# A change to a kernel

A Trainium2 kernel in raw Bass. Each change is traced through the code before it is run; then its result is given, and at the end why.

## The inputs

From the reference program:

~~~python
D_MODEL = 1024
BATCH = 1
SEQ = 1024
DEPTH = 2
DEC_BATCH = 8
DEC_SEQ = 16
PAST_LEN = 256
CHUNK = 64
QBLOCK = 128
N_GROUPS = 4
GROUP_W = D_MODEL // N_GROUPS
MIX_W = N_GROUPS * GROUP_W
EPS = 1e-6
MLA_H = 4
MLA_DN = 64
MLA_DR = 32
MLA_DV = GROUP_W // MLA_H
MLA_R = 128
ROPE_THETA = 10000.0
DIFF_H = 4
DIFF_DH = GROUP_W // (2 * DIFF_H)
SGU_H = 4
SGU_CHUNK = 128
SGU_DC = GROUP_W // SGU_H
GDN_H = 4
GDN_DK = GROUP_W // GDN_H
GDN_DV = GROUP_W // GDN_H
GDN_CONV = 4
GDN_CHUNK = 64
D_FF = 2816
FFN_CONV = 3
T5_BUCKETS = 32
T5_MAX_DIST = 128
IN_COLS = (MLA_H * (MLA_DN + MLA_DR), MLA_R, MLA_DR,
           2 * DIFF_H * DIFF_DH, 2 * DIFF_H * DIFF_DH, 2 * DIFF_H * DIFF_DH,
           GROUP_W, GROUP_W,
           3 * GROUP_W, GROUP_W, GDN_H, GDN_H)
D_IN = sum(IN_COLS)
kernel_name = 'hybrid_streaming_encoder_step'
~~~

The reference program's inputs, by name, type and shape:

~~~text
x_prompt: float32 [1, 1024, 1024]
x_sample: float32 [8, 16, 1024]
cache_mla_latent: float32 [2, 8, 256, 128]
cache_mla_krope: float32 [2, 8, 256, 32]
cache_diff_k: float32 [2, 8, 256, 4, 2, 32]
cache_diff_v: float32 [2, 8, 256, 4, 64]
state_gdn_conv: float32 [2, 8, 3, 768]
state_gdn_s: float32 [2, 8, 4, 64, 64]
state_ffn_conv: float32 [2, 8, 2, 5632]
t5_table: float32 [32, 4]
final_g: float32 [1024]
norm1_g: float32 [2, 1024]
w_in: float32 [2, 1024, 2856]
mla_lat_g: float32 [2, 128]
mla_w_uk: float32 [2, 128, 4, 64]
mla_w_uv: float32 [2, 128, 4, 64]
diff_lam_q1: float32 [2, 32]
diff_lam_k1: float32 [2, 32]
diff_lam_q2: float32 [2, 32]
diff_lam_k2: float32 [2, 32]
diff_sub_g: float32 [2, 64]
sgu_ln_g: float32 [2, 256]
sgu_ln_b: float32 [2, 256]
sgu_w: float32 [2, 4, 128, 128]
sgu_b: float32 [2, 4, 128]
gdn_conv_w: float32 [2, 4, 768]
gdn_a_log: float32 [2, 4]
gdn_dt_bias: float32 [2, 4]
gdn_norm_g: float32 [2, 64]
w_out: float32 [2, 1024, 1024]
norm2_g: float32 [2, 1024]
ffn_w_up: float32 [2, 1024, 5632]
ffn_conv_w: float32 [2, 3, 5632]
ffn_w_down: float32 [2, 2816, 1024]
~~~

## The kernel

This version passes the check below. Parts that the changes do not touch are left out, as marked.

~~~python
from contextlib import ExitStack, contextmanager
import concourse.bass as bass
from concourse import mybir
F32 = mybir.dt.float32
F32R = mybir.dt.float32r
ALU = mybir.AluOpType
ACT = mybir.ActivationFunctionType
AX_X = mybir.AxisListType.X
P = 128
DEPTH = 2
D_MODEL, SEQ, DEC_BATCH, DEC_SEQ, PAST = 1024, 1024, 8, 16, 256
SAMPLE = DEC_BATCH * DEC_SEQ
TOK = SEQ + SAMPLE
KD = D_MODEL // P
TT = TOK // P
PT_TILES = SEQ // P
NB, BLK = 3, TOK // 3
HEADS, HD = 4, 64
# ... lines 19 to 67 left out
    tiles, ups = [], 0
# ... lines 69 to 78 left out
def build(nc, d):
    top = ExitStack()
    with top:
# ... lines 82 to 85 left out
        def at(name, shape, byte, dtype=F32):
            used[name] = used.get(name, 0) + 1
            size = 4
            for n in shape[1:]:
                size *= n
            byte = int(byte)
            assert byte % 32 == 0 and byte + size <= 4 * slab, (name, byte, size)
            return nc.alloc_sbuf_tensor_at(name if used[name] == 1 else f"{name}_{used[name]}", shape, dtype,
                                           offset=base + byte)
        def R(rows, more=0):
            return 49152 + int(rows * ROW) // 32 * 32 + more
# ... lines 97 to 146 left out
        PS = top.enter_context(nc.psum_tensor("PS", [P, 8, 512], F32))
        keep_names = ("w_in0", "w_in1", "w_hi", "w_lo", "x_moved", "kept_out", "out_done", "y_moved", "split_kept0", "split_kept1", "states_out")
        lsem = [top.enter_context(nc.semaphore(n)) for n in keep_names]
        w_loaded, (w_hid, w_lod, x_moved, kept_out, out_done, y_moved, kept0, kept1, states_out) = lsem[0:2], lsem[2:]
        def C(name):
            return cst[:, CC[name][0]:CC[name][1]]
# ... lines 153 to 157 left out
        def K8(name, rows, a=0, b=None):
# ... lines 159 to 171 left out
        def stage(*names):
            with ExitStack() as st:
                sems = [st.enter_context(nc.semaphore(n)) for n in names]
# ... lines 175 to 252 left out
        def bank(n, b, r=P):
# ... lines 254 to 360 left out
        def mla_stage(l):
# ... lines 362 to 368 left out
            with stage("mla_aux", "prod_ready", "freed_a", "freed_v", "lat_sq_ready", "lat_sum", "lat_ready", "kr_ready",
# ... lines 370 to 419 left out
                def _(act):
# ... lines 421 to 432 left out
                    for n in (0, 1):
                        for b in range(NB):
                            act.wait_ge(ready, (QN + n) * NB + b + 1)
                            for e in range(2):
                                ins = act.mul(qT[0:64, 2 * n + e, b * BLK:(b + 1) * BLK],
# ... lines 438 to 446 left out
                def _(dve):
# ... lines 448 to 474 left out
                    for b in range(NB):
# ... lines 476 to 479 left out
                        for hh in range(HEADS):
                            ins = dve.tensor_tensor(qT[64:96, hh, b * BLK:(b + 1) * BLK],
# ... lines 482 to 502 left out
        def diff_stage(l, bias_p):
            halves = at("split_rows", [P, 2, 2, TOK], R(24), F32R)
# ... lines 505 to 508 left out
            with stage("prod_ready", "freed_a", "dv_ready", "dv_freed", "lam_link", "lam_exp", "lam_dot", "bias_in",
# ... lines 510 to 612 left out
                def _(dve):
# ... lines 614 to 646 left out
                    for n in range(DIFF_TILES):
# ... lines 648 to 650 left out
                        for b in range(NB):
                            cols = slice(b * BLK, (b + 1) * BLK)
                            dve.wait_ge(fa, place[n, b] + 1)
                            dve.tensor_copy(halves[:, n % 2, 0, cols], src[:, cols]).then_inc(high, 1)
                            dve.wait_ge(high, n * NB + b + 1)
                            ins = dve.tensor_tensor(halves[:, n % 2, 1, cols], src[:, cols],
                                                    halves[:, n % 2, 0, cols].bitcast(F32), ALU.subtract)
                        ins.then_inc(split, 1)
# ... lines 659 to 664 left out
        def expand_stage(kT, val, lat_s):
            with stage("wide_ready", "wide_freed", "turned") as (block, (wready, wfreed, tready)):
                @block.tensor
                def _(pe):
# ... lines 669 to 677 left out
                    pe.transpose(PS[:, 6, 0:P], latT[:, SM], C("ident")).then_inc(tready, 1)
# ... lines 679 to 706 left out
        def prompt_attention(block, sems, comps, q_of, k_of, v_of, Pb, PTb, stat, bias, o_out, minus_lam=None):
            s_ready, max_done, p_done, r_ready, p_scaled, w_ready, pt_ready, pt_done, av_done, o_done, lnk = sems
            units = [(i, hh) for i in range(PT_TILES) for hh in range(HEADS)]
            U = len(units)
            def S(v, c):
# ... lines 712 to 717 left out
            def _(pe):
# ... lines 719 to 737 left out
                def values(v):
                    i, hh = units[v]
                    pe.wait_ge(pt_done, v + 1)
                    if hh == 0 and i >= 2:
                        pe.wait_ge(o_done, i - 1)
# ... lines 743 to 755 left out
            def _(dve):
# ... lines 757 to 769 left out
                for v in range(U):
# ... lines 771 to 780 left out
                    if comps == 2:
                        dve.wait_ge(p_scaled, v + 1)
                        dve.scalar_tensor_tensor(out=Pb[:, v % 2, 0, 0:n], in0=Pb[:, v % 2, 1, 0:n],
                                                 scalar=stat[:, 2, v, 1:2], in1=Pb[:, v % 2, 0, 0:n],
                                                 op0=ALU.mult, op1=ALU.add).then_inc(w_ready, 1)
# ... lines 786 to 790 left out
            def _(act):
                def copy_turned(v):
# ... lines 793 to 796 left out
                    act.copy(PTb[:, v % 2, 0:P * (i + 1)], PTP[:, 0:P * (i + 1)]).then_inc(pt_done, 1)
                def copy_out(i):
                    act.wait_ge(av_done, HEADS * (i + 1))
                    act.copy(o_out[:, :, i * P:(i + 1) * P],
                             PS[:, 6 + i % 2, 0:256].rearrange("p (t q) -> p t q", t=2)).then_inc(o_done, 1)
                for v in range(U):
                    i, hh = units[v]
                    n = P * (i + 1)
                    for c in range(comps):
# ... lines 806 to 808 left out
                        act.activation(Pb[:, v % 2, c, 0:n], S(v, c)[:, 0:n], ACT.Exp, bias=stat[:, 0, v, c:c + 1],
# ... lines 810 to 818 left out
                copy_out(PT_TILES - 1)
        class GdnStart:
            SEMS = ("zeroed", "s0_in", "moved", "decay_ready")
            LAG = 3
            MASKS = ("ident", "tri64", "neg64", "tri16", "neg16")
# ... lines 824 to 838 stand in the diff
                sp.wait_ge(self.zeroed, 1)
                for r in range(2):
                    rows = slice(64 * r, 64 * r + 64)
                    sp.dma_start(self.Sb[rows, :, :, 64 * r:64 * r + 64], d["c_gs"][l, rows]).then_inc(self.s0_in, 16)
                sp.wait_ge(self.moved, 32)
                sp.wait_ge(self.s0_in, 32)
            def decays(self, pe):
                cols8 = PS[:, 3, 384:384 + 8 * TT].rearrange("p (t c) -> p t c", c=8)
                for lo, hi, tri, blk in ((0, PT_TILES, "tri64", "blk64"), (PT_TILES, TT, "tri16", "blk16")):
                    pe.matmul(cols8[:, lo:hi, 0:4], C(tri), gd[:, lo:hi, :], start=True, stop=True)
                    mm = pe.matmul(cols8[:, lo:hi, 4:8], C(blk), gd[:, lo:hi, :], start=True, stop=True)
                mm.then_inc(self.decay_ready, 1)
            def columns(self, dve, link):
                for e, name in enumerate(self.MASKS):
                    for c in range(2):
                        ch = slice(64 * c, 64 * c + 64)
                        dve.tensor_copy(self.near[ch, e, :], C(name)[ch, ch])
                dve.memset(self.vn[:, :], 0.0)
                dve.memset(self.S[:, :, :, :], 0.0)
# ... lines 858 to 860 left out
        def head_norm_stage(parts, div, eps, prepare=None, sums_of=None, load=None, start=None):
# ... lines 862 to 866 left out
            col = at("head_col", [P, TT, 8], R(28))
            eps_c = at("head_eps", [P, TT, 8], R(28, 288))
            with stage("sq_ready", "sum_ready", "back_ready", "norm_done", "head_link", "recip_done", "root_done",
# ... lines 870 to 897 left out
                def _(act):
# ... lines 899 to 907 left out
                    def root(b):
# ... lines 909 to 914 left out
                        act.copy(inv[0:rows, b, :], PS[0:rows, 3, 0:BLK]).then_inc(row_done, 1)
# ... lines 916 to 949 left out
                def _(dve):
# ... lines 951 to 969 left out
                    def apply(b):
                        for n, (src, scale, gate) in enumerate(parts):
                            u = b * tiles + n
                            dve.wait_ge(back_ready, u + 1)
                            ins = dve.scalar_tensor_tensor(out=part(src, b), in0=part(src, b), scalar=scale,
                                                           in1=PS[:, 4 + u % BACK, 0:BLK], op0=ALU.mult, op1=ALU.mult)
                            if gate is not None:
                                link(ins)
                                dve.wait_ge(silu_done, len(gates))
                                ins = dve.tensor_tensor(part(src, b), part(src, b), part(gate, b), ALU.mult)
                            ins.then_inc(norm_done, 1)
# ... lines 981 to 987 left out
        def diff_gdn_stage(l, bias):
            pad = GDN_TAPS - 1
            W, S0 = conv_rows(GDN_TAPS)
            L = W - pad
# ... lines 992 to 1008 left out
            def S(c):
# ... lines 1010 to 1028 left out
            with stage(*names) as (block, sems):
# ... lines 1030 to 1193 left out
                def _(dve):
                    def attention():
# ... lines 1196 to 1208 left out
                        for v in range(U):
# ... lines 1210 to 1215 left out
                            dve.scalar_tensor_tensor(out=Pb[:, v % 2, 0, 0:n], in0=Pb[:, v % 2, 1, 0:n],
                                                     scalar=stat[:, 2, v, 1:2], in1=Pb[:, v % 2, 0, 0:n],
                                                     op0=ALU.mult, op1=ALU.add).then_inc(w_ready, 1)
# ... lines 1219 to 1227 left out
                    def projection():
                        link = Link(dve, glnk)
                        for t in range(ITEMS):
                            n, j = divmod(t - 26, TILE_ITEMS)
                            if 0 <= n < 6 and j % 2 == 0 and j // 2 < GDN_TAPS:
# ... lines 1233 to 1241 left out
                                else:
                                    ins = dve.scalar_tensor_tensor(out=acc[:, 0:L], in0=r[:, j:j + L], scalar=w,
# ... lines 1244 to 1246 left out
                                    else:
                                        ins.then_inc(cdone, 1)
# ... lines 1249 to 1251 left out
                def _(act):
                    def attention():
# ... lines 1254 to 1260 left out
                        def copy_out(m):
                            pair, i = divmod(m, PT_TILES)
                            act.wait_ge(av_done, 2 * (m + 1))
                            act.copy(d_out[:, pair, i * P:(i + 1) * P], PS[:, 5, 0:P]).then_inc(o_done, 1)
# ... lines 1265 to 1283 left out
                    def projection():
                        for t in range(ITEMS):
# ... lines 1286 to 1289 left out
                            if j == 0 and 0 <= u < GDN_TILES * NB:
# ... lines 1291 to 1297 left out
                                if n >= 6:
                                    act.copy(r[:, b * BLK:(b + 1) * BLK], src).then_inc(fa, 1)
                                elif b < 2:
                                    act.copy(r[:, pad + b * BLK:pad + (b + 1) * BLK], src).then_inc(fa, 1)
                                else:
                                    rest = SEQ - 2 * BLK
                                    act.copy(r[:, pad + 2 * BLK:pad + SEQ], src[:, 0:rest])
                                    act.copy(sample_view(r, GDN_TAPS, pad, DEC_SEQ),
# ... lines 1306 to 1310 left out
        def gdn_mix_stage(l, begun):
            order = [0, 2, 1, 3]
            LAG = begun.LAG
            dc, vn, S, Sb, qd = begun.dc, begun.vn, begun.S, begun.Sb, begun.qd
            near = begun.near
            gb = at("g_wide", [P, HEADS, 64], R(22, 0))
            TF = at("T_last", [P, HEADS, 64], R(22, 1024))
            ec = at("exp_col", [P, TT, 8], R(22, 2336))
            LT = at("decay_gap", [P, HEADS, 64], R(22, 2624))
            LTn = at("decay_gap_strict", [P, HEADS, 64], R(22, 3648))
            Er = at("exp_row", [P, 2, P], R(22, 4672))
            kb = at("k_beta", [P, 256], R(22, 7168))
            kt = at("k_tail", [P, LAG, 256], R(22, 9792))
            kbT = at("k_betaT", [P, 2, P], R(22, 12864))
            N0 = at("N_first", [P, HEADS, 64], R(22, 13888))
# ... lines 1326 to 1332 stand in the diff
            ktm = at("k_tail_masked", [P, DEC_BATCH, 256], R(31.3, 8192))
            ws_rows = at("ws_rows", [P, 256], R(31.3, 16384))
            IDENT, TRI, NEG_ = 0, (3, 1), (4, 2)
# ... lines 1336 to 1347 stand in the diff
                halves = (slice(0, 64), slice(64, 128))
                def levels(k):
                    return 4 if k == 0 else 6
                def tile_of(k):
                    return PT_TILES if k == 0 else k - 1
                def levels_before(k, less):
                    return sum(levels(j) - less for j in range(k))
                def chunks_before(k):
                    return 0 if k == 0 else 2 * k - 1
                def states_before(k):
                    return 0 if k == 0 else ROUNDS + 2 * (k - 1)
                def flat(ap):
                    return ap.rearrange("p o i -> p (o i)")
                def powers(s):
                    return W[:, 1 + s % 2]
                def walk(prep, level, scan):
# ... lines 1364 to 1370 stand in the diff
                                level(k, s)
                            if k >= 1:
                                scan(k - 1, s)
                            if prep_step is not None and k + 1 < TT:
                                prep(k + 1, prep_step)
                @block.sync
                def _(sp):
                    sp.wait_ge(st_done, ROUNDS)
                    for r in range(2):
                        rows = slice(64 * r, 64 * r + 64)
                        sp.dma_start(d["o_gs_s"][l, rows], Sb[rows, :, :, 64 * r:64 * r + 64]).then_inc(states_out, 16)
# ... lines 1382 to 1391 stand in the diff
                    for k in range(TT):
                        pool.wait_ge(gap_exp, k + 1)
                        pool.tensor_tensor(LTn[:, :, :], LT[:, :, :], masked(NEG_[int(k >= 1)]),
                                           ALU.mult).then_inc(gap_masked, 1)
                        pool.wait_ge(gap_masked, 2 * k + 1)
                        pool.tensor_tensor(LT[:, :, :], LT[:, :, :], masked(TRI[int(k >= 1)]),
                                           ALU.mult).then_inc(gap_masked, 1)
                        if k == 1:
                            pool.wait_ge(kb_ready, 1)
                            for b in range(DEC_BATCH):
                                ins = pool.tensor_scalar(ktm[:, b, :], kt[:, 0, :], C("batch_of_row")[:, b:b + 1],
                                                         None, ALU.mult)
                            ins.then_inc(ktm_ready, 1)
                        pool.wait_ge(nt0_done, k + 1)
                        pool.wait_ge(power_done, levels_before(k, 0))
                        pool.tensor_tensor(powers(1)[:, :, 64:128], NT0[:, :, :], masked(IDENT),
                                           ALU.add).then_inc(t1_done, 1)
                @block.tensor
                def _(pe):
                    def prep(k, i):
                        t = tile_of(k)
                        cols = slice(t * P, (t + 1) * P)
                        if i == 0:
                            pe.wait_ge(g_wide_ready, k + 1)
                            if k >= 1:
                                pe.wait_ge(n0_done, k)
# ... lines 1418 to 1427 left out
                        elif i == 1:
                            if k >= 1:
                                pe.wait_ge(qk_done, k)
# ... lines 1431 to 1450 left out
                        else:
                            pe.wait_ge(nt0_done, k + 1)
                            pe.wait_ge(qk_done, k + 1)
                            for o in range(HEADS):
                                for ch in halves:
                                    mm = pe.matmul(PS[ch, 3, o * 64:(o + 1) * 64], NT0[ch, o, :], C("ident")[ch, ch],
                                                   start=True, stop=True)
                            mm.then_inc(n0_ready, 1)
                    def level(k, s):
                        L = levels(k)
                        pe.wait_ge(power_done, levels_before(k, 0) + s)
                        if s == 0:
                            pe.wait_ge(nt0_done, k + 1)
                            pe.wait_ge(n0_done, k + 1)
                            if k >= 1:
                                pe.wait_ge(n_done, levels_before(k, 1))
                        else:
                            pe.wait_ge(n_done, levels_before(k, 1) + s)
                            pe.wait_ge(t1_done, k + 1)
                        lo = 0 if s <= L - 3 else 64
                        hi = 64 if s == 0 else P
                        for o in range(HEADS):
                            for ch in halves:
                                n = N0[ch, o, :] if s == 0 else N[ch, s % 2, o, :]
                                moved = NT0[ch, o, :] if s == 0 else powers(s)[ch, o, lo:hi]
                                mm = pe.matmul(PS[ch, 5, o * P + lo:o * P + hi], n, moved, start=True, stop=True)
                        mm.then_inc(power_ready, 1)
                        if s < L - 1:
                            for o in range(HEADS):
# ... lines 1480 to 1486 stand in the diff
                        if i == 0:
# ... lines 1488 to 1532 stand in the diff
                                    mm = pe.matmul(PS[:, 0, n * P + 16 * b:n * P + 16 * b + 16], Sb[:, b, n, :],
                                                   wT[:, n, bc], start=True, stop=True)
                            mm.then_inc(ws_ready, 1)
# ... lines 1536 to 1555 stand in the diff
                                    for n in range(2):
                                        mm = pe.matmul(PS[:, half, (2 * (b % 2) + n) * P:(2 * (b % 2) + n + 1) * P],
# ... lines 1558 to 1569 stand in the diff
                def _(act):
                    act.activation(flat(ec), flat(dc), ACT.Exp).then_inc(ec_ready, 1)
                    def prep(k, i):
                        if i == 0:
                            act.wait_ge(dec_ready, k + 1)
                            if k >= 1:
                                act.wait_ge(qd_ready, k)
                            act.activation(flat(Er), PS[:, 3, 256:512], ACT.Exp).then_inc(er_done, 1)
                        elif i == 1:
                            act.wait_ge(gap_arg, k + 1)
                            act.activation(LT[:, :, :], LT[:, :, :], ACT.Exp).then_inc(gap_exp, 1)
                        elif i == 2:
                            act.wait_ge(kbT_ready, k + 1)
                            act.copy(flat(kbT), PS[:, 3, 0:256]).then_inc(kbT_done, 1)
                        elif i == 4:
                            act.wait_ge(n0_ready, k + 1)
                            act.copy(flat(N0), PS[:, 3, 0:256]).then_inc(n0_done, 1)
# ... lines 1587 to 1610 stand in the diff
                    link = Link(dve, lnk)
                    def wide(ap):
                        return ap.unsqueeze(2).to_broadcast([P, HEADS, HD])
                    def by_head(ap):
                        return ap.rearrange("p (m e) -> p m e", m=HEADS)
                    def by_side(ap):
                        return ap.rearrange("p (r n) i -> p r (n i)", r=2)
                    def widen(k):
# ... lines 1619 to 1623 left out
                        for o in range(HEADS):
                            hh = order[o]
                            ins = dve.tensor_copy(gb[:, o, :], gd[:, t, hh:hh + 1].to_broadcast([P, 64]))
                        ins.then_inc(g_wide_ready, 1)
                    widen(0)
                    def prep(k, i):
                        t, v = tile_of(k), k % LAG
                        vq = LAG if k == 0 else v
                        cols = slice(t * P, (t + 1) * P)
                        step = 64 if t < PT_TILES else 16
                        if i == 0:
                            dve.wait_ge(er_done, k + 1)
                            for o in range(HEADS):
                                hh = order[o]
                                ins = dve.tensor_scalar(LT[:, o, :], PS[:, 3, o * 64:(o + 1) * 64], dc[:, t, hh:hh + 1],
                                                        0.0, ALU.subtract, ALU.min)
                            ins.then_inc(gap_arg, 1)
                        elif i == 1:
# ... lines 1642 to 1644 left out
                            k_ps, v_ps = PS[:, 4, 0:256], PS[:, 4, 256:512]
                            link(dve.tensor_tensor(by_head(kb[:, :]), by_head(k_ps), wide(beta[:, t, :]), ALU.mult))
                            dve.tensor_tensor(by_head(kt[:, v, :]), by_head(k_ps), wide(ec[:, t, 4:8]), ALU.mult)
                            dve.tensor_tensor(by_head(sol[:, v, 0, :]), by_head(v_ps), wide(beta[:, t, :]), ALU.mult)
# ... lines 1649 to 1675 stand in the diff
                        dve.wait_ge(power_ready, levels_before(k, 0) + s + 1)
                        got = PS[:, 5, :].rearrange("p (o i) -> p o i", o=HEADS)
                        if s == 0:
                            ins = dve.tensor_copy(powers(1)[:, :, 0:64], got[:, :, 0:64])
                        elif s <= L - 3:
                            b = s % 2
                            kept = W[:, 0:b + 2:b + 1, :, 64:128].rearrange("p z o i -> p o z i")
                            ins = dve.tensor_tensor(powers(s + 1).rearrange("p o (z i) -> p o z i", z=2),
                                                    got.rearrange("p o (z i) -> p o z i", z=2), kept, ALU.add)
                        else:
                            out = TF[:, :, :] if s == L - 1 else powers(s + 1)[:, :, 64:128]
                            ins = dve.tensor_tensor(out, got[:, :, 64:128], powers(s)[:, :, 64:128], ALU.add)
                        ins.then_inc(power_done, 1)
                    def add_round(r):
                        dve.wait_ge(st_ready, r + 1)
                        ps = PS[:, r % 2, :].rearrange("p (b n e) -> p b n e", b=2, n=2)
                        for h in range(2):
                            rows = slice(64 * h, 64 * h + 64)
                            for n in range(2):
                                sb = Sb[rows, 2 * r:2 * r + 2, n, rows]
                                ins = dve.tensor_tensor(sb, sb, ps[rows, :, n, rows], ALU.add)
# ... lines 1697 to 1720 stand in the diff
                            for r in range(2):
                                rows = slice(64 * r, 64 * r + 64)
                                for n in range(2):
# ... lines 1724 to 1732 stand in the diff
            o_hi = at("o_hi", [P, KD, TOK], R(27.5), F32R)
            o_lo = at("o_lo", [P, KD, TOK], R(19.5), F32R)
            sq = (at("out_sq_even", [P, BLK], 13696), at("out_sq_odd", [P, BLK], R(19)))
            gain = G("norm2_g")
            pieces = (o_mla, o_diff, o_sgu, y[:, 0:2, :])
            with stage("prod_ready", "added", "o_high", "o_low", "o_low_pool", "sq_ready", "sq_added", "h_hi") as (
# ... lines 1739 to 1744 left out
                def _(pe):
# ... lines 1746 to 1750 left out
                    for u, (n, b) in enumerate(units):
# ... lines 1752 to 1795 left out
                def _(pool):
                    for b in range(NB):
                        low(pool, 0, b).then_inc(olp, 1)
                    for n in range(KD):
                        w_low(pool, OUT_W + n + 2)
                        if n >= 2:
                            for b in range(NB):
# ... lines 1803 to 1805 left out
                                pool.tensor_tensor(ss[:, b, :], ss[:, b, :], sq[i % 2][:, :], ALU.add).then_inc(sqa, 1)
                @block.vector
                def _(dve):
# ... lines 1809 to 1811 left out
                    for u, (n, b) in enumerate(units):
# ... lines 1813 to 1815 left out
                        dve.tensor_tensor(xs, xs, bank(n, b), ALU.add).then_inc(added, 1)
# ... lines 1817 to 1821 left out
        def ffn_stages(l):
            pad = FFN_TAPS - 1
            W, _ = conv_rows(FFN_TAPS)
            L = W - pad
# ... lines 1826 to 1834 left out
            with stage("aux_in", "up_ready", "up_freed", "down_ready", "added",
# ... lines 1836 to 1988 left out
                def _(dve):
# ... lines 1990 to 2023 left out
                    def convolve(c, t):
# ... lines 2025 to 2032 left out
                        for tap in range(1, FFN_TAPS):
                            for a, b in ((0, L // 2), (L // 2, L)):
                                ins = dve.scalar_tensor_tensor(out=acc[:, a:b], in0=row[:, tap + a:tap + b], scalar=w(tap),
# ... lines 2036 to 2058 left out
                    def add(u):
# ... lines 2060 to 2086 left out
        def samples_stage(l, lat_s):
# ... lines 2088 to 2098 left out
            with stage("mla_q_ready", "mla_q_out", "mla_s_ready", "mla_max_done", "mla_p_done", "mla_pn_done",
# ... lines 2100 to 2248 left out
                def _(dve):
# ... lines 2250 to 2279 left out
                    def diff():
# ... lines 2281 to 2286 left out
                        for t in range(2):
                            for hc in range(4):
                                ins = dve.tensor_scalar(
# ... lines 2290 to 2513 left out
def layouts(a):
# ... lines 2515 to 2519 left out
    def tiled(w):
        L, K, N = w.shape
# ... lines 2522 to 2528 left out
    cols = [q[..., 0:64].reshape(DEPTH, D_MODEL, 256), q[..., 64:96].reshape(DEPTH, D_MODEL, P),
            swapped(q[..., 64:96]).reshape(DEPTH, D_MODEL, P), w[:, :, 384:512], kr, swapped(kr), zero,
            w[:, :, 544:800], w[:, :, 800:1056], w[:, :, 1312:1568], w[:, :, 1824:2592], w[:, :, 2592:2848]]
# ... lines 2532 to 2585 left out
    row, col = i[:, None], i[None, :]
# ... lines 2587 to 2593 left out
        same = row // w_ == col // w_
# ... lines 2595 to 2668 left out
~~~

## The check

Each version is built for the chip and then run in the instruction-level simulator with its race detector on. The run must end, and the outputs must be finite and agree with the reference within bounds. A version can fail by a data race, a semaphore race, a deadlock, NaN or inf, wrong values, a read of memory that it has not written, or a refusal by the build. The simulator fills memory that was never written with NaN and refuses most reads of bytes that still belong to an earlier tile.

## Change 1, to the kernel above

~~~diff
--- before.py
+++ after.py
@@ -824,15 +824,14 @@
             def __init__(self):
                 self.dc = at("decay_col", [P, TT, 8], R(22, 2048))
                 self.vn = at("v_new", [P, 256], R(22, 39680))
-                self.S = at("S", [P, 2, 2, P], R(22, 40704))
+                self.S = at("S", [P, 2, 2, 64], R(22, 40704))
                 self.Sb = at("gdn_Sb", [P, DEC_BATCH, 2, P], R(31.3))
-                self.qd = at("q_decayed", [P, self.LAG + 1, 2, 2, P], R(20))
+                self.qd = at("q_decayed", [P, self.LAG + 1, 2, P], R(20))
                 self.near = at("chunk_masks", [P, 5, 64], R(22, 5696))
             def take(self, sems):
                 self.zeroed, self.s0_in, self.moved, self.decay_ready = sems
             def clear(self, pool):
                 pool.memset(self.Sb[:, :, :, :], 0.0).then_inc(self.zeroed, 1)
-                pool.memset(self.qd[:, :, :, :, :], 0.0)
             def load(self, sp):
                 sp.dma_start(x[:, :, :], x_keep).then_inc(self.moved, 16)
                 sp.dma_start(gate_b[:, :, :], gate_keep).then_inc(self.moved, 16)
@@ -1326,7 +1325,7 @@
             NT0 = at("NT_first", [P, HEADS, 64], R(22, 15936))
             N = at("N_power", [P, 2, HEADS, 64], R(22, 17984))
             W = at("NT_and_T", [P, 3, HEADS, P], R(22, 20032))
-            QK = at("QKT", [P, LAG, HEADS, P], R(22, 26176))
+            QK = at("QKT", [P, LAG, HEADS, 64], R(22, 26176))
             sol = at("sol", [P, LAG, 2, 256], R(22, 32320))
             wT = at("wT", [P, 2, P], R(22, 38464))
             gl = at("g_last", [P, LAG, 2, 8], R(22, 39488))
@@ -1336,12 +1335,12 @@
             names = ("g_wide_ready", "dec_ready", "ec_ready", "er_done",
                      "gap_arg", "gap_exp", "gap_masked", "kv_ready", "kb_ready", "qd_ready", "kbT_ready", "kbT_done",
                      "gk_ready", "nt0_done", "qk_done", "n0_ready", "n0_done", "power_ready", "power_done", "n_ready",
-                     "n_done", "t1_done", "rhs_ready", "sol_done", "wT_ready", "wT_done", "ws_ready", "ws_copied",
+                     "n_done", "t1_done", "rhs_ready", "sol_done", "wT_done", "ws_ready", "ws_copied",
                      "ws_turned", "vn_done", "st_ready", "st_done", "o_ready", "o_done", "ktm_ready", "blanked", "gdn_link")
             with stage(*names) as (block, sems):
                 (g_wide_ready, dec_ready, ec_ready, er_done, gap_arg, gap_exp,
                  gap_masked, kv_ready, kb_ready, qd_ready, kbT_ready, kbT_done, gk_ready, nt0_done, qk_done, n0_ready,
-                 n0_done, power_ready, power_done, n_ready, n_done, t1_done, rhs_ready, sol_done, wT_ready, wT_done,
+                 n0_done, power_ready, power_done, n_ready, n_done, t1_done, rhs_ready, sol_done, wT_done,
                  ws_ready, ws_copied, ws_turned, vn_done, st_ready, st_done, o_ready, o_done, ktm_ready, blanked,
                  lnk) = sems
                 ROUNDS = DEC_BATCH // 2
@@ -1364,7 +1363,7 @@
                     for i in range(5):
                         prep(0, i)
                     for k in range(TT + 1):
-                        for s, prep_step in enumerate((1, 2, 3, None, 4, None, None)):
+                        for s, prep_step in enumerate((1, 2, 3, None, 4, None)):
                             if s == 0 and k + 1 < TT:
                                 prep(k + 1, 0)
                             if k < TT and s < levels(k):
@@ -1382,10 +1381,9 @@
                     sp.wait_ge(st_done, states_before(TT))
                     for r in range(2):
                         rows = slice(64 * r, 64 * r + 64)
-                        sp.dma_start(d["o_gs_p"][l, rows], S[rows, 0, :, 64 * r:64 * r + 64]).then_inc(states_out, 16)
+                        sp.dma_start(d["o_gs_p"][l, rows], S[rows, 0, :, :]).then_inc(states_out, 16)
                 @block.gpsimd
                 def _(pool):
-                    pool.memset(QK[:, :, :, :], 0.0).then_inc(blanked, 1)
                     pool.memset(W[:, 0, :, 64:128], 0.0).then_inc(blanked, 1)
                     def masked(e):
                         return near[:, e, :].unsqueeze(1).to_broadcast([P, HEADS, 64])
@@ -1480,7 +1478,7 @@
                                 for ch in halves:
                                     n = N0[ch, o, :] if s == 0 else N[ch, s % 2, o, :]
                                     nt = NT0[ch, o, :] if s == 0 else powers(s)[ch, o, 0:64]
-                                    mm = pe.matmul(PS[ch, 6, o * 64:(o + 1) * 64], nt, n, start=True, stop=True)
+                                    mm = pe.matmul(PS[ch, 2, o * 64:(o + 1) * 64], nt, n, start=True, stop=True)
                             mm.then_inc(n_ready, 1)
                     def scan(k, i):
                         v = k % LAG
@@ -1488,45 +1486,51 @@
                             pe.wait_ge(power_done, levels_before(k + 1, 0))
                             pe.wait_ge(kb_ready, k + 1)
                             if k >= 1:
-                                pe.wait_ge(sol_done, k)
+                                pe.wait_ge(o_done, k)
+                                pe.wait_ge(st_done, states_before(k))
+                            for c, ch in enumerate(halves):
+                                for n in range(2):
+                                    for r, rows in enumerate(halves):
+                                        hh = 2 * n + r
+                                        mm = pe.matmul(PS[rows, c, n * 64:(n + 1) * 64], sol[ch, v, 1, hh * HD:(hh + 1) * HD],
+                                                       TF[ch, 2 * r + n, :], start=True, stop=True)
+                            mm.then_inc(rhs_ready, 1)
                             for o in range(HEADS):
                                 hh = order[o]
                                 for ch in halves:
-                                    mm = pe.matmul(PS[ch, 7, hh * P:(hh + 1) * P], TF[ch, o, :],
-                                                   sol[ch, v, :, hh * HD:(hh + 1) * HD], start=True, stop=True)
+                                    mm = pe.matmul(PS[ch, 7, hh * HD:(hh + 1) * HD], TF[ch, o, :],
+                                                   sol[ch, v, 0, hh * HD:(hh + 1) * HD], start=True, stop=True)
                             mm.then_inc(rhs_ready, 1)
-                        elif i == 1:
-                            pe.wait_ge(sol_done, k + 1)
-                            if k >= 1:
-                                pe.wait_ge(o_done, k)
-                            for n in range(2):
-                                mm = pe.transpose(PS[:, 2, 256 + n * P:256 + (n + 1) * P],
-                                                  sol[:, v, 1, n * P:(n + 1) * P], C("ident"))
-                            mm.then_inc(wT_ready, 1)
-                        elif i < 6 and k >= 1:
-                            c = (i - 2) // 2
-                            ch = slice(64 * c, 64 * c + 64)
-                            if i % 2 == 0:
+                        elif i < 5 and k >= 1:
+                            c = (i - 1) // 2
+                            ch = halves[c]
+                            if i % 2 == 1:
                                 if c == 0:
                                     pe.wait_ge(wT_done, k + 1)
                                     pe.wait_ge(qd_ready, k + 1)
+                                    pe.wait_ge(sol_done, k + 1)
                                 pe.wait_ge(st_done, states_before(k) + c)
                                 for n in range(2):
-                                    mm = pe.matmul(PS[ch, 0, n * P:(n + 1) * P], wT[:, n, ch], S[:, c, n, :],
-                                                   start=True, stop=True)
+                                    for r, rows in enumerate(halves):
+                                        mm = pe.matmul(PS[ch, r, n * 64:(n + 1) * 64], wT[rows, n, ch], S[rows, c, n, :],
+                                                       start=True, stop=True)
                                 mm.then_inc(ws_ready, 1)
                                 for n in range(2):
-                                    pe.matmul(PS[:, 2, n * P:(n + 1) * P], S[:, c, n, :], qd[:, v, c, n, :],
-                                              start=(c == 0 and n == 0), stop=False, skip_group_check=True)
+                                    for rows in halves:
+                                        pe.matmul(PS[rows, (6, 7)[c], n * 64:(n + 1) * 64], S[rows, c, n, :],
+                                                  qd[rows, v, n, ch], start=(n == 0), stop=False, skip_group_check=True)
                             else:
                                 pe.wait_ge(vn_done, chunks_before(k) + c + 1)
                                 for n in range(2):
-                                    mm = pe.matmul(PS[:, 1, n * P:(n + 1) * P], kt[ch, v, n * P:(n + 1) * P],
-                                                   vn[ch, n * P:(n + 1) * P], start=True, stop=True)
+                                    for r, rows in enumerate(halves):
+                                        hh = slice(n * P + 64 * r, n * P + 64 * r + 64)
+                                        mm = pe.matmul(PS[rows, 1, n * 64:(n + 1) * 64], kt[ch, v, hh], vn[ch, hh],
+                                                       start=True, stop=True)
                                 mm.then_inc(st_ready, 1)
-                        elif i == 2:
+                        elif i == 1:
                             pe.wait_ge(wT_done, 1)
                             pe.wait_ge(qd_ready, 1)
+                            pe.wait_ge(sol_done, 1)
                             for b in range(DEC_BATCH):
                                 bc = slice(16 * b, 16 * b + 16)
                                 for n in range(2):
@@ -1536,20 +1540,21 @@
                             for b in range(DEC_BATCH):
                                 bc = slice(16 * b, 16 * b + 16)
                                 for n in range(2):
-                                    pe.matmul(PS[:, 2, n * P + 16 * b:n * P + 16 * b + 16], Sb[:, b, n, :],
-                                              qd[:, LAG, 0, n, bc], start=(b == 0 and n == 0), stop=False,
+                                    col = n * 64 + 16 * (b % 4)
+                                    pe.matmul(PS[:, (6, 7)[b // 4], col:col + 16], Sb[:, b, n, :],
+                                              qd[:, LAG, n, bc], start=(b % 4 == 0 and n == 0), stop=False,
                                               skip_group_check=True)
-                        elif i == 3:
+                        elif i == 2:
                             pe.wait_ge(ws_copied, 1)
                             for n in range(2):
                                 mm = pe.transpose(PS[:, 1, n * P:(n + 1) * P], ws_rows[:, n * P:(n + 1) * P], C("ident"))
                             mm.then_inc(ws_turned, 1)
-                        elif i < 6:
-                            if i == 4:
+                        elif i < 5:
+                            if i == 3:
                                 pe.wait_ge(vn_done, 1)
                                 pe.wait_ge(ktm_ready, 1)
                             for half in range(2):
-                                r = 2 * (i - 4) + half
+                                r = 2 * (i - 3) + half
                                 if r >= 2:
                                     pe.wait_ge(st_done, r - 1)
                                 for b in (2 * r, 2 * r + 1):
@@ -1558,12 +1563,14 @@
                                                        ktm[:, b, n * P:(n + 1) * P], vn[:, n * P:(n + 1) * P],
                                                        start=True, stop=True)
                                 mm.then_inc(st_ready, 1)
-                        if i == 6:
-                            for r in range(2):
-                                for n in range(2):
-                                    mm = pe.matmul(PS[64 * r:64 * r + 64, 2, n * P:(n + 1) * P],
-                                                   vn[:, n * P + 64 * r:n * P + 64 * r + 64], QK[:, v, 2 * r + n, :],
-                                                   start=False, stop=True, skip_group_check=True)
+                        if i == 5:
+                            pe.wait_ge(vn_done, chunks_before(k + 1))
+                            for n in range(2):
+                                for c, r in ((0, 0), (1, 1), (0, 1), (1, 0)):
+                                    hh = slice(n * P + 64 * r, n * P + 64 * r + 64)
+                                    mm = pe.matmul(PS[halves[r], (6, 7)[c], n * 64:(n + 1) * 64], vn[halves[c], hh],
+                                                   QK[halves[c], v, 2 * r + n, :], start=False, stop=True,
+                                                   skip_group_check=True)
                             mm.then_inc(o_ready, 1)
                     walk(prep, level, scan)
                 @block.scalar
@@ -1587,24 +1594,23 @@
                     def level(k, s):
                         if s < levels(k) - 1:
                             act.wait_ge(n_ready, levels_before(k, 1) + s + 1)
-                            act.copy(flat(N[:, (s + 1) % 2]), PS[:, 6, 0:256]).then_inc(n_done, 1)
+                            act.copy(flat(N[:, (s + 1) % 2]), PS[:, 2, 0:256]).then_inc(n_done, 1)
                     def scan(k, i):
                         t = tile_of(k)
                         v = k % LAG
                         if i == 0:
-                            act.wait_ge(rhs_ready, k + 1)
-                            act.copy(sol[:, v, :, :].rearrange("p k (h e) -> p h k e", h=HEADS),
-                                     PS[:, 7, :].rearrange("p (h k e) -> p h k e", h=HEADS, k=2)).then_inc(sol_done, 1)
-                        elif i == 1:
-                            act.wait_ge(wT_ready, k + 1)
-                            act.copy(flat(wT), PS[:, 2, 256:512]).then_inc(wT_done, 1)
-                        elif i == 2 and k == 0:
+                            act.wait_ge(rhs_ready, 2 * k + 1)
+                            act.copy(wT[:, :, :].rearrange("p n (c i) -> p n c i", c=2),
+                                     PS[:, 0:2, 0:P].rearrange("p c (n i) -> p n c i", n=2)).then_inc(wT_done, 1)
+                            act.wait_ge(rhs_ready, 2 * k + 2)
+                            act.copy(sol[:, v, 0, :], PS[:, 7, 0:256]).then_inc(sol_done, 1)
+                        elif i == 1 and k == 0:
                             act.wait_ge(ws_ready, 1)
                             act.copy(ws_rows[:, :], PS[:, 0, 0:256]).then_inc(ws_copied, 1)
-                        elif i == 6:
+                        elif i == 5:
                             act.wait_ge(o_ready, k + 1)
-                            act.copy(y[:, 0:2, t * P:(t + 1) * P],
-                                     PS[:, 2, 0:256].rearrange("p (n i) -> p n i", n=2)).then_inc(o_done, 1)
+                            act.copy(y[:, 0:2, t * P:(t + 1) * P].rearrange("p n (c i) -> p n c i", c=2),
+                                     PS[:, 6:8, 0:P].rearrange("p c (n i) -> p n c i", n=2)).then_inc(o_done, 1)
                     walk(prep, level, scan)
                 @block.vector
                 def _(dve):
@@ -1649,27 +1655,21 @@
                             dve.tensor_tensor(by_head(sol[:, v, 1, :]), by_head(kb[:, :]), wide(ec[:, t, 0:4]), ALU.mult
                                               ).then_inc(kb_ready, 1)
                         elif i == 2:
-                            for c in range(2 if t < PT_TILES else 1):
-                                ch = slice(64 * c, 64 * c + 64) if t < PT_TILES else slice(0, P)
-                                dve.tensor_tensor(qd[:, vq, c, :, ch], y[:, 0:2, cols][:, :, ch], Er[:, :, ch], ALU.mult)
+                            dve.tensor_tensor(qd[:, vq], y[:, 0:2, cols], Er[:, :, :], ALU.mult)
                             dve.tensor_copy(gl[:, v, :, 0:P // step], Er[:, :, :].rearrange(
                                 "p n (c i) -> p n c i", i=step)[:, :, :, step - 1]).then_inc(qd_ready, 1)
                         elif i == 3:
                             dve.wait_ge(gk_ready, k + 1)
                             dve.wait_ge(gap_masked, 2 * k + 2)
                             if k == 0:
-                                dve.wait_ge(blanked, 2)
+                                dve.wait_ge(blanked, 1)
                             else:
                                 dve.wait_ge(t1_done, k)
                             gk = PS[:, 3:5, :]
                             dve.tensor_tensor(by_side(NT0), gk[:, :, 0:P], by_side(LTn), ALU.mult
                                               ).then_inc(nt0_done, 1)
-                            for ch in halves:
-                                ins = dve.tensor_tensor(
-                                    QK[ch, v, :, ch].rearrange("p (r n) i -> p r n i", r=2),
-                                    gk[ch, :, P:2 * P].rearrange("p r (n i) -> p r n i", n=2),
-                                    LT[ch, :, :].rearrange("p (r n) i -> p r n i", r=2), ALU.mult)
-                            ins.then_inc(qk_done, 1)
+                            dve.tensor_tensor(by_side(QK[:, v]), gk[:, :, P:2 * P], by_side(LT), ALU.mult
+                                              ).then_inc(qk_done, 1)
                             widen(k + 1)
                     def level(k, s):
                         L = levels(k)
@@ -1697,24 +1697,23 @@
                         ins.then_inc(st_done, 1)
                     def scan(k, i):
                         v = k % LAG
-                        if k >= 1 and i in (2, 4):
-                            c = i // 2 - 1
-                            ch = slice(64 * c, 64 * c + 64)
+                        if k >= 1 and i in (1, 3):
+                            c = i // 2
+                            ch = halves[c]
                             dve.wait_ge(ws_ready, chunks_before(k) + c + 1)
-                            dve.tensor_tensor(vn[ch, :], sol[ch, v, 0, :], PS[ch, 0, 0:256],
+                            dve.tensor_tensor(vn[ch, :].rearrange("p (n r e) -> p n r e", n=2, r=2),
+                                              sol[ch, v, 0, :].rearrange("p (n r e) -> p n r e", n=2, r=2),
+                                              PS[ch, 0:2, 0:P].rearrange("p r (n e) -> p n r e", n=2),
                                               ALU.subtract).then_inc(vn_done, 1)
-                        elif k >= 1 and i in (3, 5):
+                        elif k >= 1 and i in (2, 4):
                             c = i // 2 - 1
                             dve.wait_ge(st_ready, states_before(k) + c + 1)
-                            for r in range(2):
-                                rows = slice(64 * r, 64 * r + 64)
-                                for n in range(2):
-                                    ins = dve.scalar_tensor_tensor(
-                                        out=S[rows, 1 - c, n, rows], in0=S[rows, c, n, rows],
-                                        scalar=gl[rows, v, n, c:c + 1],
-                                        in1=PS[rows, 1, n * P + 64 * r:n * P + 64 * r + 64], op0=ALU.mult, op1=ALU.add)
+                            for n in range(2):
+                                ins = dve.scalar_tensor_tensor(
+                                    out=S[:, 1 - c, n, :], in0=S[:, c, n, :], scalar=gl[:, v, n, c:c + 1],
+                                    in1=PS[:, 1, n * 64:(n + 1) * 64], op0=ALU.mult, op1=ALU.add)
                             ins.then_inc(st_done, 1)
-                        elif k == 0 and i == 3:
+                        elif k == 0 and i == 2:
                             dve.wait_ge(ws_turned, 1)
                             dve.tensor_tensor(vn[:, :], sol[:, v, 0, :], PS[:, 1, 0:256],
                                               ALU.subtract).then_inc(vn_done, 1)
@@ -1724,9 +1723,9 @@
                                     sb = Sb[rows, :, n, rows]
                                     link(dve.tensor_tensor(sb, sb, gl[rows, v, n, :].unsqueeze(2
                                                            ).to_broadcast([64, 8, 64]), ALU.mult))
-                        elif k == 0 and i in (4, 5):
-                            add_round(2 * (i - 4))
-                            add_round(2 * (i - 4) + 1)
+                        elif k == 0 and i in (3, 4):
+                            add_round(2 * (i - 3))
+                            add_round(2 * (i - 3) + 1)
                     walk(prep, level, scan)
         def out_stage(l):
             units = [(n, b) for n in range(KD) for b in range(NB)]
~~~

### Trace

1. Hunks in order.
 - `GdnStart`: `S` becomes [P,2,2,64], `qd` becomes [P,4,2,P], and the `qd` memset goes.
 - `QK` becomes [P,3,4,64].
 - Semaphore `wT_ready` goes from names and unpacking.
 - `walk`: seven steps become six.
 - SP: the final store reads `S[rows, 0, :, :]`. Pool: the `QK` memset with its `blanked` increment goes.
 - PE `level`: N moves from bank 6 to bank 2.
 - PE `scan`: step 0 makes wT directly (banks 0, 1) and sol (bank 7); all later steps move one earlier; ws goes to banks 0/1, state to bank 1, outputs to banks 6/7.
 - ACT: N from bank 2, wT from banks 0:2, sol from bank 7, y from banks 6:8.
 - DVE: one `qd` op, one `QK` op, `blanked` waited at 1, new vn and S operands, steps shifted.

2. Names and first writes. `qd[:, vq]` is [P,2,128] and gets every element from `y[:, 0:2, cols]` times `Er`; slot 3 for k=0, slots 0..2 after. `QK[:, v]` is filled in all 4×64 columns by `by_side(QK[:, v])`, so neither lost memset leaves unwritten bytes. `blanked` has one incrementer left, the `W` memset, and the wait is 1. `S` is still cleared by `dve.memset(self.S[:, :, :, :], 0.0)`. In the printed lines `wT_ready` has neither waiter nor increment left. All buffers shrink.

3. Is the compact `QK` the same data? The old source was `gk[ch, :, P:2 * P]` split as `p r (n i)` with i=64, already compact in each half and only scattered into columns `ch`. The new line takes the same columns for both halves, and `LT` is [P,4,64]. In `scan`, partition half c of `QK` supplies the 64 columns of half c, written to bank (6,7)[c]. For k=0 the 16-token batches lie inside 64-token halves. Closed.

4. Is wT right without the transpose? For (c,n,r), lhsT is `sol[ch, v, 1, hh*HD...]` and rhs is `TF[ch, 2*r+n, :]`, giving out[e,i] = sum_j sol[j,e] TF[j,i], the transpose of the old product. `order=[0,2,1,3]`: o=2r+n gives r0n0→0, r0n1→2, r1n0→1, r1n1→3, which equals hh=2n+r. ACT reads `PS[:, 0:2, 0:P]` as (c,(n i)) into wT as n,(c i). Partition 64r+e, column 64c+i matches the old layout. `sol[:, v, 1]` is no longer overwritten, and nothing printed later reads it as solved data.

5. State arithmetic. ws: `wT[rows, n, ch]` with `S[rows, c, n, :]`, K=64, lands in `PS[ch, r, n*64]`. The vn line reads `p r (n e) -> p n r e` against sol as (n r e), so heads are 2n+r on both sides. State: `kt[ch,v,hh]`, `vn[ch,hh]` into `PS[rows,1,n*64]`, and DVE forms all 128 partitions with scalar `gl[:, v, n, c:c+1]`, each half holding its own head. Chunk 1 writes S index 0, which SP stores after `states_before(9)` = 4+16 = 20. Each DVE op has at most one PSUM tensor input, and matmul operand pairs share start partitions.

6. PSUM bits. Chunk c: n=0 for both row halves has start, clearing (6,7)[c] on each half; n=1 without start finds clear bits and overwrites; QK without start then adds. The Trainium skill's PSUM page states clearing per bank and written quadrants, which covers this. Bank 7 carries bits from sol, but the start of chunk 1 clears them. Samples: b=0 starts bank 6 and b=4 starts bank 7, columns n*64+16*(b%4). Closed.

7. Bank reuse, k=0. wT goes to banks 0/1 with no wait, as first users in the stage. sample ws into bank 0 waits `wT_done` 1, and banks 6/7 wait `sol_done` 1. Transposes into bank 1 follow `ws_copied`. Rounds 0,1 into banks 0,1 follow `vn_done` 1 and `ktm_ready`; rounds 2,3 wait `st_done` 1,2.
 k=1: step 0 waits `o_done` 1 and `st_done` 4, so banks 0, 1, 6 and 7 have been drained. ws chunk 0 waits `wT_done` 2, `sol_done` 2. Chunk 1 waits `st_done` 5.
 k=8: `st_done` 18 before step 0, final count 20. `vn_done` at step 5 is `chunks_before(9)` = 17 = 1+2·8. Bank 2 is N's alone in the printed lines, and level s waits `n_done` for the preceding copy.

8. Counts and deadlock. `rhs_ready` rises twice per k; ACT waits 2k+1 and 2k+2, in PE's issue order. Per step for k>=1: PE 1 needs ACT 0; DVE 1 needs PE 1; PE 2 needs DVE 1; DVE 2 needs PE 2; PE 3 needs DVE 2; PE 4 needs DVE 3; ACT 5 needs PE 5. For k=0: ACT 1 copies ws, PE 2 turns it, DVE 2 makes vn, PE 3 uses it. The shift is the same on every engine. Six steps still cover levels 0..5 of L=6. The earlier `o_done` wait needs ACT's step 5 of the previous trip, already behind it in ACT's stream. No cycle.

9. SBUF reuse. wT is rewritten by ACT after `rhs_ready`, whose matmuls follow the previous ws on PE; the Trainium skill's TensorE page says matmuls complete in program order. vn is rewritten after `ws_ready` of the new tile, later on PE than the old QK read. `qd` and `QK` slots return after three tiles: tile k+1 writes in trip k, tile k-2 was read in trip k-1. The QK write waits `gk_ready`; DVE's prep step 1 has an unprinted wait, but its kb input from bank 4 must follow PE's prep for that tile. S index 1-c is written after `st_ready`, behind every earlier PE read of it.

10. Do different row tiles meet in one bank and quadrant? wT: bank c takes only row tile c. ws: bank r takes only row tile r. State in bank 1 uses row tile c, but follows `vn_done` (ws read) and precedes `st_done`. sol and the query products use row tile equal to their output half. QK: bank 6 takes row tile 0 and bank 7 row tile 1.
 One crossing case is the query product of chunk 1 (row tile 0, bank 7, lower half) against QK's (1,0) (row tile 1, same place). `vn_done` traces to ws, issued just before the query product, so it does not itself order them.
 While the next tile's levels run, PE's level 5 waits `power_done` of level 4, whose matmuls follow the query product: ordered.

11. In the last trip, k=TT, no level runs. What then separates them is the `vn_done` wait at step 4 (a DVE op over 256 elements per lane), four state matmuls and three QK matmuls. The query product is four 64-column matmuls issued straight after ws. Program-order completion and that gap place the accumulate after it, though no semaphore names it. Possible objection, not a certain failure.

12. The arithmetic, bits, counts and buffer reuse all close. The riskiest new access is QK (1,0) accumulating in bank 7 from another row tile; `pe.wait_ge(vn_done, chunks_before(k + 1))`, with in-order matmul completion and the intervening work, closes it except for a strict reading of the last trip. The forecast is a pass, with a PSUM conflict there as the main remaining risk.

Verdict before the run: it passes the check (chance of passing: 80 in 100).

### Result

The version failed with a data race.

~~~text
PsumBankConflict: PSUM bank conflict (core 0): PE WRITE(PS) and the earlier PE WRITE(PS) both use PSUM bank 7, partitions 0-31, and nothing orders them: the earlier instruction is PE instruction #4467 and engine PE is only synchronized with PE instructions through #4464. PSUM collision: two Tensor Engine matmuls from different row tiles (stationary operands at SBUF partitions 0 and 64, tiling mode 64x64) write the same PSUM bank quadrant (partitions 0-63 and 0-63) without ordering. The PE array runs different row tiles of one tiling mode concurrently; on trn2 this is NRT error 1004 (PSUM_COLLISION) at 4 or more fp32 columns per matmul and silently wrong sums at 1-2 columns.
Prior Instruction I-8847 :  PE Matmult out=[dt.float32@PS_set+3648:[[4096, 64], [1, 64]]] in=[dt.float32@q_decayed_6583_set+704:[[1024, 64], [1, 64]], dt.float32@S_6581_set+192:[[256, 64], [1, 64]]] start_tensor_calc=False stop_tensor_calc=False tile_size=(64, 64) tile_position=(0, 0) 
Current Instruction I-8858 :  PE Matmult out=[dt.float32@PS_set+3584:[[4096, 64], [1, 64]]] in=[dt.float32@QKT_6818_set+49664:[[768, 64], [1, 64]], dt.float32@v_new_6580_set+16384:[[256, 64], [1, 64]]] start_tensor_calc=False stop_tensor_calc=True tile_size=(64, 64) tile_position=(64, 0) 
~~~

## Trying a fix

Step 11: #4467, the earlier matmul, is tile 8's query product, chunk 1, n=1 (PS+3648, row tile 0); the current one is QK (1,0) at PS+3584, row tile 64. `vn_done` reaches only #4464, the last ws. The repair needs a wait traced to the later state matmuls: `st_done`.

~~~diff
--- before.py
+++ after.py
@@ -1566,4 +1566,5 @@
                         if i == 5:
                             pe.wait_ge(vn_done, chunks_before(k + 1))
+                            pe.wait_ge(st_done, states_before(k + 1))
                             for n in range(2):
                                 for c, r in ((0, 0), (1, 1), (0, 1), (1, 0)):
~~~

DVE raises `st_done` after `st_ready`, which the chunk 1 state matmuls increment behind the query product, so the accumulate is ordered after it. The count is 4 for the samples and 20 for the last tile, both reached in DVE step 4, which needs nothing from PE step 5, so no deadlock appears. The other row-tile crossings already have waits. What remains is a wrong value that the abort hid. Chance of passing: 90 in 100.

The patched version passed the check.

The run confirms the added `st_done` wait; the patched version was not run on a chip. It cures the fault, since `st_done` follows state matmuls issued behind the query product. It gives up the overlap of the QK matmuls with DVE's last state update in each trip, although `st_ready` would order enough. The "tile 8" named above, before the patch, is k=8: `return PT_TILES if k == 0 else k - 1` gives tile 7, and tile 8 holds the samples.

## Why change 1 failed

The deciding rule is in the message: different row tiles of one tiling mode may not write one bank quadrant unordered. Before the change, the query and output matmuls spanned all 128 rows, so no two row tiles met there. A chip would get error 1004 if the two overlapped at 64 columns. The DVE round trip and state matmuls between make overlap doubtful; not run.

The trace in hindsight. Step 10 named the exact pair and step 11 the exact trip, then dropped it: "Program-order completion and that gap place the accumulate after it, though no semaphore names it." Step 12 repeated that `pe.wait_ge(vn_done, chunks_before(k + 1))` with in-order completion "closes it". Elapsed time and completion order were taken for an ordering of the writes. The Trainium skill's TensorE page shows row tiles running concurrently although they finish in order.

The printed code showed the gap: `mm.then_inc(ws_ready, 1)` stands before the query matmuls, none of which has an increment, and `if k < TT and s < levels(k)` removes the only other order in the last trip. Bank 6 is safe, since chunk 1's ws follows chunk 0's query product and `vn_done` traces to that ws.

To carry over. When full-height matmuls are split into 64-row tiles, list each pair from different row tiles of one tiling mode that writes the same PSUM bank and quadrant, and require a semaphore wait that traces to the earlier matmul or to one that PE issues after it, or an explicit drain on PE between the two, also in the last trip where other work drops out.
